# A change to a kernel

A Trainium2 kernel in raw Bass for eight cores. Each change is traced through the code before it is run; then its result is given, and at the end why.

## The inputs

From the reference program:

~~~python
D_MODEL = 1024
BATCH = 4
SEQ = 4096
DEPTH = 1
PLE_DIM = 256
HEAD_DIM = 64
DILATED_CFG = ((128, 1), (512, 4), (2048, 16))
N_GROUPS = 3
HEADS_PER_GROUP = 8
ATT_HEADS = N_GROUPS * HEADS_PER_GROUP
ATT_QKV = ATT_HEADS * HEAD_DIM
ATT_OUT = HEADS_PER_GROUP * HEAD_DIM
ROT_DIM = HEAD_DIM // 4
ROPE_THETA = 500000.0
GLA_HEADS = 4
GLA_DK = 128
GLA_DV = 256
GLA_KEY = GLA_HEADS * GLA_DK
GLA_VAL = GLA_HEADS * GLA_DV
GLA_GATE_RANK = 16
GLA_TAU = 16.0
GLA_CHUNK = 64
EPS = 1e-6
IN_SPLITS = (ATT_QKV, ATT_QKV, ATT_QKV, ATT_OUT,
             GLA_KEY, GLA_KEY, GLA_VAL, GLA_GATE_RANK, GLA_VAL,
             D_MODEL, D_MODEL)
IN_COLS = sum(IN_SPLITS)
def setup_inputs(seed: int = 0) -> dict:
    key = jax.random.key(seed)
    ks = jax.random.split(key, 18)
    f32 = jnp.float32
    def nrm(k, shape, fan_in):
        return jax.random.normal(k, shape, f32) * (fan_in ** -0.5)
    def gain(k, shape):
        return 1.0 + 0.1 * jax.random.normal(k, shape, f32)
    return {
        "x": jax.random.normal(ks[0], (BATCH, SEQ, D_MODEL), f32),
        "p": jax.random.normal(ks[1], (DEPTH, BATCH, SEQ, PLE_DIM), f32),
        "positions": jnp.broadcast_to(jnp.arange(SEQ, dtype=jnp.int32), (BATCH, SEQ)),
        "norm_g": gain(ks[2], (DEPTH, D_MODEL)),
        "w_in": nrm(ks[3], (DEPTH, D_MODEL, IN_COLS), D_MODEL),
        "qk_norm_q": gain(ks[4], (DEPTH, HEAD_DIM)),
        "qk_norm_k": gain(ks[5], (DEPTH, HEAD_DIM)),
        "gla_gate_w2": nrm(ks[6], (DEPTH, GLA_GATE_RANK, GLA_KEY), GLA_GATE_RANK),
        "gla_gate_b": 0.1 * jax.random.normal(ks[7], (DEPTH, GLA_KEY), f32),
        "gla_norm_g": gain(ks[8], (DEPTH, GLA_DV)),
        "w_att_proj": nrm(ks[9], (DEPTH, ATT_OUT, D_MODEL), ATT_OUT),
        "w_gla_proj": nrm(ks[10], (DEPTH, GLA_VAL, D_MODEL), GLA_VAL),
        "w_out": nrm(ks[11], (DEPTH, D_MODEL, D_MODEL), D_MODEL),
        "ple_norm_g": gain(ks[12], (DEPTH, D_MODEL)),
        "w_ple_gate": nrm(ks[13], (DEPTH, D_MODEL, D_MODEL), D_MODEL),
        "w_ple": nrm(ks[14], (DEPTH, PLE_DIM, D_MODEL), PLE_DIM),
    }
~~~

## The kernel

This version passes the check below. Parts that the changes do not touch are left out, as marked.

~~~python
import numpy as np
import ml_dtypes
import concourse.bass as bass
import concourse.mybir as mybir
from concourse.bass_utils import run_bass_kernel_spmd
F32 = mybir.dt.float32
BF16 = mybir.dt.bfloat16
I32 = mybir.dt.int32
AF = mybir.ActivationFunctionType
ALU = mybir.AluOpType
AX = mybir.AxisListType
NPBF = ml_dtypes.bfloat16
D = 1024
T = 2048
NT = T // 128
# ... lines 16 to 37 left out
        self.d, self.gidx, self.r, self.B, self.halo = d, gidx, r, B, halo
# ... lines 39 to 41 left out
        self.J = B - 16 // d
        self.kt, self.vt, self.qt = tile, tile + 1, tile + 2
        self.prev_halo = False
def _schedule():
    blocks, NB = _blocks()
# ... lines 47 to 49 left out
        for (r, B, halo, bid) in blocks[d]:
# ... lines 51 to 59 left out
GRP, NB = _schedule()
ALLB = [b for g in GRP for b in g]
# ... lines 62 to 64 left out
for _b in ALLB:
    FREED_BY[_b.kt] = ("k_free", _b.n + 1)
    FREED_BY[_b.vt] = ("v_free", _b.n + 1)
# ... lines 68 to 84 stand in the diff
        cols = ((0, C_QA + gi * 512, 512), (512, C_KA + gi * 512, 512), (1024, C_VA + gi * 512, 512))
# ... lines 86 to 91 stand in the diff
    def __init__(self, nc):
# ... lines 93 to 96 left out
        self.banks = [nc.alloc_psum_tensor("bank%d" % i, [128, 512], F32).ap() for i in range(8)]
        self.bankb = [b.bitcast(BF16) for b in self.banks]
# ... lines 99 to 104 left out
        self.pT_d = din("pT", [256, T], F32)
# ... lines 106 to 114 left out
        self.w_in = din("w_in", [D, 10256], F32)
# ... lines 116 to 123 left out
    def alloc(self, name, shape, dt):
        nbytes = int(np.prod(shape[1:])) * (4 if dt in (F32, I32) else 2)
        off = (self.top + 63) // 64 * 64
        self.top = off + nbytes
        assert self.top <= 229344, ("SBUF overflow", self.top)
        self.count += 1
        return self.nc.alloc_sbuf_tensor_at("%s_%d" % (name, self.count), list(shape), dt, offset=off).ap()
    def ring(self, name, n, shape, dt):
        return [self.alloc(name, shape, dt) for _ in range(n)]
    def sbuf(self):
        self.top = 16512
        self.cbf = self.alloc("cbf", [128, 13 * 128], BF16)
        self.ident = self.cbf[:, 0:128]
# ... lines 137 to 151 stand in the diff
        XBASE = self.top
        self.wbuf = self.ring("wbuf", 2, [128, 8, 1536], BF16)
        XW = self.top
        self.cosg = self.alloc("cosg", [128, NB, 2, 16], F32)
        self.sing = self.alloc("sing", [128, NB, 2, 16], F32)
        XA = self.top
# ... lines 158 to 164 stand in the diff
        self.top = base
        self.stg1 = self.ring("stg", 3, [128, 512], F32)
        self.xt = self.ring("xt", 6, [128, D], F32)
# ... lines 168 to 179 left out
        self.top = base
        self.stg2 = self.ring("stg", 4, [128, 512], F32)
        self.ost = self.ring("ost", 3, [128, 2, 260], BF16)
# ... lines 183 to 191 left out
        self.qT = self.ring("qT", 4, [128, 4, 128], BF16)
        self.kT = self.ring("kT", 5, [128, 4, 128], BF16)
# ... lines 194 to 197 left out
    def sbuf_gla(self, base):
        self.top = base
        self.ubT = self.alloc("ubT", [128, 8, T], BF16)
# ... lines 201 to 212 left out
        self.lgl = [vb[:, c, 1024:1536] for c in (3, 4, 5)]
# ... lines 214 to 216 left out
        self.ktk = [gb[:, 4 * i:4 * i + 4, 1296:1424] for i in range(2)]
# ... lines 218 to 221 left out
        self.ss3 = self.alloc("ss", [128, 4], F32)
# ... lines 223 to 234 stand in the diff
        self.stg4 = self.ring("stg", 4, [128, 8, 128], F32)
# ... lines 236 to 259 stand in the diff
SIGNALS = (
# ... lines 261 to 263 left out
    "v_one", "k_mm", "v_mm", "q_mm", "k_free", "v_free", "q_free", "sqk", "sqq", "ssq", "lnv", "rs", "rt1", "rt2",
    "gtab", "rot", "tr", "kT", "qT", "scores", "ex", "pv", "pvA_out", "pvB_out", "rl", "uab", "ua_tr", "ua", "w2_cast", "gprod",
    "st_out0", "st_out1", "st_out2", "nat_in0", "nat_in1", "nat_in2",
# ... lines 267 to 275 stand in the diff
    sp = nc.sync
    for dst, src in ((m.cbf, m.cbf_d), (m.trif, m.trif_d), (m.ngT, m.ng_d), (m.pngT, m.png_d), (m.gqb, m.gq_d),
                     (m.gkb, m.gk_d), (m.gqk, m.gqk_d), (m.gnb, m.gn_d), (m.w2aug, m.w2_d)):
        sp.dma_start(out=dst, in_=src).then_inc(s["const_in"], 16)
    sp.dma_start(out=m.posi, in_=m.posb).then_inc(s["pos_in"], 16)
    sp.dma_start(out=m.invt, in_=m.invf).then_inc(s["pos_in"], 16)
# ... lines 282 to 288 left out
        sp.dma_start(out=m.stg3[c % 2], in_=m.w_in[c * 128:(c + 1) * 128, C_VG:C_VG + 1024]).then_inc(
            s["wv_in%d" % (c % 2)], 16)
# ... lines 291 to 293 left out
def sp_norm(nc, m, s):
    sp = nc.sync
# ... lines 296 to 298 left out
        sp.dma_start(out=m.xt[j % 6], in_=m.xs[j * 128:(j + 1) * 128, :]).then_inc(s["x_in%d" % (j % 6)], 16)
    x_load(0)
    x_load(1)
    for j in range(32):
        if j + 2 < 32:
            x_load(j + 2)
        if j < 24:
            if j >= 3:
                sp.wait_ge(s["w1_cast"], j - 2)
            b, o, c0, w, c = FIRST_STEPS[j]
            sp.dma_start(out=m.stg1[j % 3][:, 0:w], in_=m.w_in[c * 128:(c + 1) * 128, c0:c0 + w]).then_inc(
                s["w1_in%d" % (j % 3)], 16)
def sp_attention(nc, m, s):
    sp = nc.sync
# ... lines 313 to 321 stand in the diff
                    sp.wait_ge(s["st_out%d" % k], 16 * len(range(k, 32, 3)))
            if b.J >= 3:
                sp.wait_ge(s["pv"], 4 * (32 + b.J - 3) + 4)
# ... lines 325 to 327 left out
        if c is not None and c.d != 1:
            sp.wait_ge(s["pvA_out"], c.m + 1)
            sp.wait_ge(s["pvB_out"], c.m + 1)
# ... lines 331 to 357 stand in the diff
    for fc in range(1, 8):
        steps += [("fc", fc, p) for p in range(4)]
# ... lines 360 to 365 stand in the diff
def merge_on_dve(step):
    return step[0] == "fc" and FC_PART[step[2]][2]
MERGE_DVE = [sum(1 for x in MERGE_STEPS[:k] if merge_on_dve(x)) for k in range(len(MERGE_STEPS) + 1)]
MERGE_ACT = [k - MERGE_DVE[k] for k in range(len(MERGE_STEPS) + 1)]
# ... lines 370 to 374 left out
def sp_merge(nc, m, s):
    sp = nc.sync
# ... lines 377 to 384 stand in the diff
            else:
                sp.wait_ge(s["m_casta"], MERGE_ACT[k - 3])
        st = m.stg4[k % 4]
        if step[0] == "fc":
            src, nch = srcs[step[2]]
            fc = step[1]
# ... lines 391 to 410 stand in the diff
        sp.dma_start(out=m.xt5[J % 3], in_=m.xs[T + J * 128:T + (J + 1) * 128, :]).then_inc(s["xr_in%d" % (J % 3)], 16)
# ... lines 412 to 430 left out
        pv = m.bankb[j % 4][:, 0:1024].rearrange("p (c t) -> p c t", t=128)
# ... lines 432 to 434 left out
def pe_attention(nc, m, s):
# ... lines 436 to 438 left out
    def project(b, tile, col, done):
        W = m.wbuf[b.gidx % 2][:, :, col:col + 512]
# ... lines 441 to 443 left out
        for c in range(8):
            mm = pe.matmul(m.banks[tile % 3], lhsT=m.hsrc(b.L0, 128, b.d, c), rhs=W[:, c, :], start=(c == 0), stop=(c == 7))
        mm.then_inc(s[done], 1)
    def transposes(b):
        pvw = m.bankb[3].rearrange("p (w c t) -> p w c t", w=2, t=128)
        if b.n >= 1:
# ... lines 450 to 457 stand in the diff
            for c in range(4):
                t = pe.transpose(out=pvw[:, w, c, :], in_=flat[:, c * 128:(c + 1) * 128], identity=m.ident)
        t.then_inc(s["tr"], 1)
    def out_transposes(e):
# ... lines 462 to 468 stand in the diff
            pe.wait_ge(s["ua"], e.J)
        for k in range(4):
            t = pe.transpose(out=pvt[:, k, :], in_=flat[:, k * 128:(k + 1) * 128], identity=m.ident)
        t.then_inc(s["ua_tr"], 1)
    def scores(b, st):
        call = 2 * b.m + st
        msk = m.mask4h if b.prev_halo else m.mask4
        kT, pkT, qT = m.kT[b.n % 5], m.kT[(b.n - 1) % 5], m.qT[b.m % 4]
# ... lines 477 to 495 left out
        J = b.J
# ... lines 497 to 504 left out
    def pv(b, st, which):
        e = 4 * b.m + 2 * st + which
        V, pV, PT = m.V[b.n % 7], m.V[(b.n - 1) % 7], m.PT[e % 4]
        bank = m.banks[6 + st]
# ... lines 509 to 513 left out
        for pi in range(2):
# ... lines 515 to 518 left out
            mm = pe.matmul(reg, lhsT=PT[:, (2 * pi + 1) * 128:(2 * pi + 2) * 128], rhs=V[:, h, :], start=False, stop=True,
# ... lines 520 to 534 stand in the diff
            pv(c, 0, 0)
            pv(c, 0, 1)
# ... lines 537 to 551 stand in the diff
    pe = nc.tensor
    pe.wait_ge(s["w2_cast"], 72)
# ... lines 554 to 573 left out
        pe.matmul(m.banks[5], lhsT=m.glr[j % 3], rhs=m.w2aug, start=True, stop=True).then_inc(s["lgt_ps"], 1)
# ... lines 575 to 607 left out
        for half in range(2):
# ... lines 609 to 615 left out
        tv = m.bankb[3][:, 0:512].rearrange("p (h t) -> p h t", t=128)
# ... lines 617 to 681 left out
    for k, (tg, which, fc) in enumerate(Z_TILES):
        W = m.Wzg if which == "g" else m.Wza
# ... lines 684 to 689 left out
def pe_merge(nc, m, s):
    pe = nc.tensor
    pe.wait_ge(s["z_out"], 48)
    for it in range(32):
# ... lines 694 to 700 left out
        for p, (poff, src, nk, goff) in enumerate(((0, m.uaT, 4, 4), (12, m.ubT, 8, 20))):
# ... lines 702 to 708 left out
            if it >= 2:
                pe.wait_ge(s["sg"], 2 * (it - 2) + p + 1)
# ... lines 711 to 759 stand in the diff
    act.wait_ge(s["const_in"], 144)
    for k, dst in enumerate((m.sinT, m.cosT)):
# ... lines 762 to 769 left out
def act_norm(nc, m, s):
    act = nc.scalar
    def stats(j):
        col = m.ss1[:, j:j + 1]
        act.wait_ge(s["x_in%d" % (j % 6)], 16 * (j // 6 + 1))
        if j >= 1:
            act.wait_ge(s["x_sq"], j)
        act.activation(out=m.junk, in_=m.xt[j % 6], func=AF.Square, accum_out=col).then_inc(s["x_sq"], 1)
        act.wait_ge(s["x_sq"], j + 1)
        act.activation(out=col, in_=col, func=AF.Sqrt, scale=1.0 / D, bias=EPS).then_inc(s["x_root"], 1)
    stats(0)
    stats(1)
    for j in range(32):
        if j + 2 < 32:
            stats(j + 2)
        if j % 2 == 0:
            act.wait_ge(s["x_tr"], j + 1)
            dst = (m.hTh if j < 16 else m.hTo)[:, :, (j % 16) * 128:(j % 16 + 1) * 128]
            pv = m.bankb[j % 4][:, 0:1024].rearrange("p (c t) -> p c t", t=128)
            act.activation(out=dst, in_=pv, func=AF.Copy).then_inc(s["hT_act"], 1)
def act_attention(nc, m, s):
# ... lines 791 to 793 left out
    act.wait_ge(s["w1_cast"], 24)
# ... lines 795 to 802 stand in the diff
        if k >= 2:
            act.wait_ge(s[TILE_DONE[k - 2][0]], TILE_DONE[k - 2][1])
# ... lines 805 to 811 stand in the diff
            inverse_root(own_before.n + own_before.m + 1)
        own_before = a if a is not None and not a.halo else None
        if a is not None:
            act.wait_ge(s["k_mm"], a.n + 1)
            if a.n + a.m >= 2:
                act.wait_ge(s["ssq"], a.n + a.m - 1)
            act.activation(out=m.sqs[(a.n + a.m) % 2], in_=m.banks[a.kt % 3], func=AF.Square, scale=0.125).then_inc(
# ... lines 819 to 821 left out
        if a is not None:
# ... lines 823 to 826 left out
            act.activation(out=m.V[a.n % 7][:, :, 0:64], in_=m.banks[a.vt % 3].rearrange("p (h e) -> p h e", e=64),
                           func=AF.Copy).then_inc(s["v_free"], 1)
        if c is not None and c.d != 1:
            act.wait_ge(s["pv"], 4 * c.m + 4)
# ... lines 831 to 858 stand in the diff
            act.activation(out=m.sqs[(a.n + a.m + 1) % 2], in_=m.banks[a.qt % 3], func=AF.Square, scale=0.125).then_inc(
                s["sqq"], 1)
# ... lines 861 to 863 left out
    for which in range(2):
# ... lines 865 to 905 left out
        for half in range(2):
# ... lines 907 to 916 left out
        J = j - 16
# ... lines 918 to 962 left out
def act_merge(nc, m, s):
# ... lines 964 to 966 left out
    def casts(ks):
        for k in ks:
# ... lines 969 to 972 left out
            st = m.stg4[k % 4]
            if step[0] == "fc":
                nch, off, _ = FC_PART[step[2]]
                fc = step[1]
                if fc >= 3:
                    act.wait_ge(s["y_ps"], 8 * (fc - 2))
                act.activation(out=m.wfc[fc % 3][:, off:off + nch, :], in_=st[:, 0:nch, :], func=AF.Copy).then_inc(
# ... lines 980 to 986 stand in the diff
            else:
                act.activation(out=dst, in_=flat, func=AF.Copy).then_inc(s["m_casta"], 1)
# ... lines 989 to 998 left out
def act_final(nc, m, s):
# ... lines 1000 to 1029 stand in the diff
    v.tensor_copy(out=m.posf, in_=m.posi).then_inc(s["posf"], 1)
# ... lines 1031 to 1057 left out
    v.tensor_tensor(out=m.gprod, in0=m.gqk[:, 0:1], in1=m.gqk[:, 1:2], op=ALU.mult).then_inc(s["gprod"], 1)
    v.wait_ge(s["table"], 2)
    for w, gain in enumerate((m.gkb, m.gqb)):
        for half in range(2):
# ... lines 1062 to 1068 left out
def dve_norm(nc, m, s):
    v = nc.vector
    v.wait_ge(s["const_in"], 144)
    def normalise(j):
        col = m.ss1[:, j:j + 1]
        v.wait_ge(s["x_root"], j + 1)
        v.reciprocal(out=col, in_=col).then_inc(s["x_rec"], 1)
        v.wait_ge(s["x_rec"], j + 1)
        if j >= 4:
            v.wait_ge(s["x_tr"], j - 3)
        v.tensor_scalar(out=m.xn[j % 4], in0=m.xt[j % 6], scalar1=col, scalar2=None, op0=ALU.mult).then_inc(s["xn"], 1)
    def cast(k):
        _, o, c0, w, c = FIRST_STEPS[k]
# ... lines 1082 to 1086 left out
    for j in range(32):
# ... lines 1088 to 1091 left out
        if j % 2 == 1:
            v.wait_ge(s["x_tr"], j + 1)
            dst = (m.hTh if j < 16 else m.hTo)[:, :, (j % 16) * 128:(j % 16 + 1) * 128]
            pv = m.bankb[j % 4][:, 0:1024].rearrange("p (c t) -> p c t", t=128)
            v.tensor_copy(out=dst, in_=pv).then_inc(s["hT_dve"], 1)
        if 1 <= j <= 24:
            cast(j - 1)
# ... lines 1099 to 1116 stand in the diff
            v.wait_ge(s["rt2"], n - 1)
        if n >= 3:
            v.wait_ge(s["tr"], n - 2)
        v.tensor_tensor(out=m.t16[n % 2][:, w], in0=bank[:, :, 0:16], in1=m.rs[x].to_broadcast([128, 8, 16]), op=ALU.mult)
        v.tensor_tensor(out=m.kqn[n % 3][:, w, :, 16:64], in0=bank[:, :, 16:64], in1=m.rs[x].to_broadcast([128, 8, 48]),
                        op=ALU.mult).then_inc(s[done], 1)
    def rotary(a):
        nw = 1 if a.halo else 2
        t = m.t16[a.n % 2][:, 0:nw]
        swapped = t.rearrange("p w h (a b) -> p w h a b", a=2)[:, :, :, 1::-1, :]
        cb = m.cosg[:, a.n, 0:nw].unsqueeze(2).to_broadcast([128, nw, 8, 16])
        v.wait_ge(s["k_free"], a.n + 1)
        if not a.halo:
            v.wait_ge(s["q_free"], a.m + 1)
        if a.n >= 1:
            v.wait_ge(s["rot"], a.n)
        v.tensor_tensor(out=m.rt1[:, 0:nw], in0=t, in1=cb, op=ALU.mult).then_inc(s["rt1"], 1)
        sb = m.sing[:, a.n, 0:nw].unsqueeze(2).to_broadcast([128, nw, 8, 16])
        v.tensor_tensor(out=m.rt2[:, 0:nw].rearrange("p w h (a b) -> p w h a b", a=2), in0=swapped,
                        in1=sb.rearrange("p w h (a b) -> p w h a b", a=2), op=ALU.mult).then_inc(s["rt2"], 1)
        v.wait_ge(s["rt1"], a.n + 1)
        v.wait_ge(s["rt2"], a.n + 1)
        v.tensor_tensor(out=m.kqn[a.n % 3][:, 0:nw, :, 0:16], in0=m.rt1[:, 0:nw], in1=m.rt2[:, 0:nw], op=ALU.add).then_inc(
            s["rot"], 1)
    def merged(c, st):
        J = c.J
        b4 = m.banks[6 + st][:, 0:260].rearrange("p (h e) -> p h e", e=65)
        v.wait_ge(s["pv"], 4 * c.m + 2 * st + 2)
        if J >= 1:
            v.wait_ge(s["uab"], 2 * J + st - 1)
        v.reciprocal(out=m.rl[st], in_=b4[:, :, 64]).then_inc(s["rl"], 1)
        v.wait_ge(s["rl"], 2 * J + st + 1)
        if J >= 2:
            v.wait_ge(s["ua_tr"], J - 1)
# ... lines 1151 to 1186 stand in the diff
    v.wait_ge(s["v_mm"], NB)
    v.wait_ge(s["pv"], 192)
    v.wait_ge(s["ua"], 16)
# ... lines 1190 to 1226 left out
        v.tensor_copy(out=m.ktk[j % 2], in_=m.bankb[3][:, 0:512].rearrange("p (h t) -> p h t", t=128)).then_inc(s["ktk"], 1)
# ... lines 1228 to 1235 left out
    def chunk_b(j):
        J = j - 16
# ... lines 1238 to 1253 left out
        if J >= 0:
            v.wait_ge(s["ors"], J + 1)
            if J >= 2:
                v.wait_ge(s["ub_ps"], J - 1)
            for h in range(4):
# ... lines 1259 to 1269 stand in the diff
    v = nc.vector
    v.wait_ge(s["ubT"], 16)
    v.wait_ge(s["ub_ps"], 16)
    v.wait_ge(s["kv_ps"], 62)
    v.wait_ge(s["o_ps"], 32)
# ... lines 1275 to 1285 stand in the diff
        v.tensor_tensor(out=dst, in0=dst, in1=m.sz[k % 2], op=ALU.mult).then_inc(s["z_out"], 1)
# ... lines 1287 to 1309 left out
        v.tensor_tensor(out=m.y1[it % 2], in0=B[0], in1=m.sg[0], op=ALU.mult).then_inc(s["y1"], 1)
# ... lines 1311 to 1319 left out
def dve_final(nc, m, s):
    v = nc.vector
    v.wait_ge(s["y_ps"], 64)
# ... lines 1323 to 1366 stand in the diff
    pool.wait_ge(s["x_sq"], 32)
# ... lines 1368 to 1372 left out
    for J in range(NT):
# ... lines 1374 to 1390 left out
    ident = np.eye(128, dtype=np.float32)
# ... lines 1392 to 1403 left out
    blocks, NB = _blocks()
    half = 8
# ... lines 1406 to 1424 left out
    for core in range(8):
# ... lines 1426 to 1452 left out
    for core in range(8):
# ... lines 1454 to 1456 left out
~~~

## The check

Each version is built for the chip and then run in the instruction-level simulator with its race detector on. The run must end, and the outputs must be finite and agree with the reference within bounds. A version can fail by a data race, a semaphore race, a deadlock, NaN or inf, wrong values, a read of memory that it has not written, or a refusal by the build. The simulator fills memory that was never written with NaN and refuses most reads of bytes that still belong to an earlier tile.

## Change 1, to the kernel above

~~~diff
--- before.py
+++ after.py
@@ -68,17 +68,18 @@
     if not _b.halo:
         FREED_BY[_b.qt] = ("q_free", _b.m + 1)
 TILE_DONE = [FREED_BY[_t] for _b in ALLB for _t in ([_b.kt] if _b.halo else [_b.kt, _b.qt])]
-def n_iter(g):
-    return len(GRP[g]) + 3
+GROUP_START = [0, len(GRP[0]), len(GRP[0]) + len(GRP[1]), NB]
 def iterations():
-    for g in range(3):
-        L = GRP[g]
-        for i in range(n_iter(g) + (1 if g == 2 else 0)):
-            a = L[i] if i < len(L) else None
-            b = L[i - 2] if 0 <= i - 2 < len(L) else None
-            c = L[i - 3] if 0 <= i - 3 < len(L) and not L[i - 3].halo else None
-            e = L[i - 4] if 0 <= i - 4 < len(L) and g == 2 and not L[i - 4].halo else None
-            yield g, i, a, b, c, e
+    for i in range(NB + 4):
+        a = ALLB[i] if i < NB else None
+        b = ALLB[i - 2] if 0 <= i - 2 < NB else None
+        c = ALLB[i - 3] if 0 <= i - 3 < NB and not ALLB[i - 3].halo else None
+        e = ALLB[i - 4] if i - 4 >= GROUP_START[2] and not ALLB[i - 4].halo else None
+        yield i, a, b, c, e
+def weight_steps(i):
+    g = 0 if i < GROUP_START[1] else 1 if i < GROUP_START[2] else 2
+    k = i - GROUP_START[g]
+    return range(24 * g + min(2 * k, 24), 24 * g + min(2 * k + 2, 24))
 def group_steps(g):
     if g < 2:
         gi = GROUPS[g + 1][1]
@@ -86,6 +87,7 @@
     else:
         cols = ((0, C_QG, 512), (512, C_KG, 512), (1024, C_GLR, 16))
     return [((g + 1) % 2, o, c0, w, c) for (o, c0, w) in cols for c in range(8)]
+NEXT_STEPS = [x for g in range(3) for x in group_steps(g)]
 FIRST_STEPS = [(0, o, c0, 512, c) for (o, c0) in ((0, C_QA + 1024), (512, C_KA + 1024), (1024, C_VA + 1024))
                for c in range(8)]
 class Memory:
@@ -137,15 +139,21 @@
         self.tri = self.cbf[:, 4 * 128:5 * 128]
         self.mask4 = self.cbf[:, 5 * 128:9 * 128]
         self.mask4h = self.cbf[:, 9 * 128:13 * 128]
-        self.trif = self.alloc("trif", [128, 128], F32)
         self.ngT = self.alloc("ngT", [128, 8], F32)
         self.pngT = self.alloc("pngT", [128, 8], F32)
+        dead = self.top
+        self.trif = self.alloc("trif", [128, 128], F32)
         self.gqb = self.alloc("gqb", [128, 64], F32)
         self.gkb = self.alloc("gkb", [128, 64], F32)
         self.gnb = self.alloc("gnb", [128, 256], F32)
         self.w2aug = self.alloc("w2aug", [32, 512], F32)
         self.gqk = self.alloc("gqk", [128, 2], F32)
         self.gprod = self.alloc("gprod", [128, 1], F32)
+        end = self.top
+        self.top = dead
+        self.pTb = [self.alloc("pTb", [128, T], BF16)]
+        assert self.top <= end
+        self.top = end
         self.hTo = self.alloc("hTo", [128, 8, T], BF16)
         self.hTh = self.alloc("hTh", [128, 8, T], BF16)
         self.uaT = self.alloc("uaT", [128, 4, T], BF16)
@@ -158,7 +166,7 @@
         self.sbuf_norm(XA)
         self.sbuf_attention(XA)
         X3 = self.sbuf_gla(XW)
-        self.sbuf_z(XBASE)
+        self.sbuf_z()
         self.sbuf_merge(XBASE, XW, X3)
         self.sbuf_final(XBASE, X3)
     def sbuf_norm(self, base):
@@ -223,12 +231,12 @@
         self.junk3 = self.alloc("junk", [128, 256], BF16)
         self.ubb = self.ring("ubb", 2, [128, 1024], BF16)
         return X3
-    def sbuf_z(self, base):
-        self.top = base
-        self.stgz = self.ring("stg", 3, [128, 1024], F32)
-        self.Wzg = self.alloc("Wzg", [128, 8, 1024], BF16)
-        self.Wza = self.alloc("Wza", [128, 8, 512], BF16)
-        self.sz = self.ring("sz", 2, [128, 512], F32)
+    def sbuf_z(self):
+        flat = self.hTh.rearrange("p c t -> p (c t)")
+        self.Wzg = flat[:, 0:8192].rearrange("p (c n) -> p c n", c=8)
+        self.Wza = flat[:, 8192:12288].rearrange("p (c n) -> p c n", c=8)
+        stage = flat[:, 12288:16384].bitcast(F32)
+        self.stgz = [stage[:, 0:1024], stage[:, 1024:2048]]
     def sbuf_merge(self, base, limit, X3):
         self.yT = self.hTh
         self.top = base
@@ -236,24 +244,29 @@
         self.wfc = self.ring("wfc", 3, [128, 28, 128], BF16)
         self.sg = self.ring("sg", 2, [128, 512], F32)
         self.y1 = self.ring("yb", 2, [128, 512], F32)
+        self.sz = self.y1
         assert self.top <= limit
         self.top = X3
         self.Wo = self.alloc("Wo", [128, 8, 1024], BF16)
         self.Wpg = self.alloc("Wpg", [128, 8, 1024], BF16)
         self.Wpl = self.alloc("Wpl", [128, 2, 1024], BF16)
+        self.pTb.append(self.alloc("pTb", [128, T], BF16))
     def sbuf_final(self, base, limit):
+        first = self.hTo.rearrange("p c t -> p (c t)").bitcast(F32)
+        second = self.ubT.rearrange("p c t -> p (c t)").bitcast(F32)
+        self.x1 = [(first if J < 8 else second)[:, (J % 8) * 1024:(J % 8 + 1) * 1024] for J in range(NT)]
+        third = self.uaT.rearrange("p c t -> p (c t)")
         self.top = base
-        self.stg5 = self.ring("stg", 3, [128, 1024], F32)
-        self.pTb = self.alloc("pTb", [128, 2, T], BF16)
+        fourth = self.alloc("xnT", [128, 8192], BF16)
+        self.xnT = [(third if J < 8 else fourth)[:, (J % 8) * 1024:(J % 8 + 1) * 1024].rearrange("p (c t) -> p c t", t=128)
+                    for J in range(NT)]
         self.xt5 = self.ring("xr", 3, [128, D], F32)
-        self.x1 = self.ring("xo", 3, [128, D], F32)
-        self.xn5 = self.ring("xm", 3, [128, D], BF16)
-        self.xnT = self.ring("xnT", 2, [128, 8, 128], BF16)
-        self.sg5 = self.ring("sgp", 2, [128, D], F32)
         self.o5 = self.ring("of", 2, [128, D], F32)
+        self.xn5 = self.ring("xm", 2, [128, D], BF16)
         self.junk5 = self.alloc("junk", [128, D], BF16)
         self.ss5 = self.alloc("ss", [128, NT], F32)
-        assert self.top <= limit
+        self.sg5 = self.xt5[0:2]
+        assert self.top <= limit, (self.top, limit)
     def hsrc(self, L0, n, step, c):
         src, s = (self.hTh, L0) if L0 < T else (self.hTo, L0 - T)
         return src[:, c, s:s + (n - 1) * step + 1:step]
@@ -267,9 +280,9 @@
     "wv_in0", "wv_in1", "wv_cast", "s_zero", "glr_ps", "glr", "lgt_ps", "ef", "sp", "lgh", "lgl", "k_ps", "q_ps",
     "cum_ps", "ek", "eq", "v_ps", "vg", "ktT", "qtT", "kt_ps", "ktk", "att_ps", "am", "o_ps", "kv_ps", "stmp", "Sb", "Sf",
     "osq", "oln", "ors", "ubb", "ub_ps", "ubT",
-    "z_in0", "z_in1", "z_in2", "z_cast", "z_ps", "sz", "z_out",
+    "z_in0", "z_in1", "z_cast", "z_ps", "sz", "z_out",
     "m_in0", "m_in1", "m_in2", "m_in3", "m_castd", "m_casta", "y_ps", "sg", "y1", "y2", "yT",
-    "f_in0", "f_in1", "f_in2", "f_cast", "xr_in0", "xr_in1", "xr_in2", "o_mm", "x1", "f_sq", "f_root", "f_rec", "xm",
+    "xr_in0", "xr_in1", "xr_in2", "o_mm", "x1", "f_sq", "f_root", "f_rec", "xm",
     "f_tr", "xnT", "ple_mm", "pg_mm", "sg5", "sg5m", "of", "out_st0", "out_st1",
 )
 def sp_program(nc, m, s):
@@ -313,9 +326,7 @@
     sp.wait_ge(s["xn"], 32)
     sp.wait_ge(s["w1_cast"], 24)
     sp.wait_ge(s["x_tr"], 32)
-    step = 0
-    for g, i, a, b, c, e in iterations():
-        steps = group_steps(g)
+    for i, a, b, c, e in iterations():
         if b is not None and b.d == 1 and not b.halo:
             if b.J == 0:
                 for k in range(3):
@@ -331,27 +342,25 @@
             row0 = (512 * c.J + c.r) if c.d == 4 else c.r
             sp.dma_start(out=m.scr[c.d][row0:row0 + 127 * c.d + 1:c.d, :],
                          in_=m.ost[c.m % 3].rearrange("p b e -> p (b e)")).then_inc(s["st_out%d" % (c.m % 3)], 16)
-        for k in range(2 * i, min(2 * i + 2, len(steps))):
-            _, o, c0, w, cc = steps[k]
+        for step in weight_steps(i):
+            _, o, c0, w, cc = NEXT_STEPS[step]
             if step >= 4:
                 sp.wait_ge(s["w2_cast"], step - 3)
             sp.dma_start(out=m.stg2[step % 4][:, 0:w], in_=m.w_in[cc * 128:(cc + 1) * 128, c0:c0 + w]).then_inc(
                 s["w2_in%d" % (step % 4)], 16)
-            step += 1
 Z_STEPS = [("g", c) for c in range(8)] + [("a", c) for c in range(8)]
 def sp_z(nc, m, s):
     sp = nc.sync
     for k, (which, c) in enumerate(Z_STEPS):
         if k == 0:
-            sp.wait_ge(s["v_ps"], 64)
-            sp.wait_ge(s["ktk"], 32)
-            sp.wait_ge(s["kv_ps"], 62)
-            sp.wait_ge(s["ub_ps"], 16)
-        if k >= 3:
-            sp.wait_ge(s["z_cast"], k - 2)
+            sp.wait_ge(s["v_ps"], 32)
+            sp.wait_ge(s["k_ps"], 16)
+            sp.wait_ge(s["glr_ps"], 17)
+        if k >= 2:
+            sp.wait_ge(s["z_cast"], k - 1)
         c0, w = (C_ZG, 1024) if which == "g" else (C_ZA, 512)
-        sp.dma_start(out=m.stgz[k % 3][:, 0:w], in_=m.w_in[c * 128:(c + 1) * 128, c0:c0 + w]).then_inc(
-            s["z_in%d" % (k % 3)], 16)
+        sp.dma_start(out=m.stgz[k % 2][:, 0:w], in_=m.w_in[c * 128:(c + 1) * 128, c0:c0 + w]).then_inc(
+            s["z_in%d" % (k % 2)], 16)
 def merge_steps():
     later = [("Wo", c) for c in range(8)] + [("Wpg", c) for c in range(8)] + [("Wpl", c) for c in range(2)]
     steps = [("fc", 0, p) for p in range(4)]
@@ -360,6 +369,7 @@
         steps += [("big",) + x for x in later[:3]]
         later = later[3:]
     steps += [("big",) + x for x in later]
+    steps += [("big", "pT", x) for x in range(4)]
     return steps
 MERGE_STEPS = merge_steps()
 FC_PART = ((4, 0, False), (8, 4, True), (8, 12, False), (8, 20, True))
@@ -377,8 +387,11 @@
     srcs = ((m.w_pa, 4), (m.w_in[:, C_GA:C_GA + 1024], 8), (m.w_pb, 8), (m.w_in[:, C_GB:C_GB + 1024], 8))
     for k, step in enumerate(MERGE_STEPS):
         if k == 0:
-            sp.wait_ge(s["z_cast"], 16)
-            sp.wait_ge(s["z_ps"], 48)
+            sp.wait_ge(s["v_ps"], 64)
+            sp.wait_ge(s["ktk"], 32)
+            sp.wait_ge(s["kv_ps"], 62)
+            sp.wait_ge(s["o_ps"], 32)
+            sp.wait_ge(s["lgl"], 32)
         if k >= 4:
             if merge_on_dve(MERGE_STEPS[k - 4]):
                 sp.wait_ge(s["m_castd"], MERGE_DVE[k - 3])
@@ -391,20 +404,21 @@
             sp.dma_start(out=st[:, 0:nch, :],
                          in_=src.rearrange("(c p) n -> p c n", p=128)[:, :, fc * 128:(fc + 1) * 128]).then_inc(
                 s["m_in%d" % (k % 4)], 16)
+        elif step[1] == "pT":
+            c, h = step[2] // 2, step[2] % 2
+            sp.dma_start(out=st.rearrange("p a b -> p (a b)"),
+                         in_=m.pT_d[c * 128:(c + 1) * 128, h * 1024:(h + 1) * 1024]).then_inc(s["m_in%d" % (k % 4)], 16)
         else:
             src = {"Wo": m.w_out, "Wpg": m.w_pg, "Wpl": m.w_ple}[step[1]]
             c = step[2]
             sp.dma_start(out=st.rearrange("p a b -> p (a b)"), in_=src[c * 128:(c + 1) * 128, :]).then_inc(
                 s["m_in%d" % (k % 4)], 16)
-F_STEPS = [(c, h) for c in range(2) for h in range(2)]
 def sp_final(nc, m, s):
     sp = nc.sync
     sp.wait_ge(s["yT"], 32)
-    for k, (c, h) in enumerate(F_STEPS):
-        if k >= 3:
-            sp.wait_ge(s["f_cast"], k - 2)
-        sp.dma_start(out=m.stg5[k % 3], in_=m.pT_d[c * 128:(c + 1) * 128, h * 1024:(h + 1) * 1024]).then_inc(
-            s["f_in%d" % (k % 3)], 16)
+    sp.wait_ge(s["y_ps"], 64)
+    sp.wait_ge(s["m_castd"], MERGE_DVE[-1])
+    sp.wait_ge(s["m_casta"], MERGE_ACT[-1])
     for J in range(NT):
         if J >= 3:
             sp.wait_ge(s["x1"], 2 * (J - 2))
@@ -450,8 +464,8 @@
             pe.wait_ge(s["kT"], b.n)
         if b.m >= 1:
             pe.wait_ge(s["qT"], b.m)
-        if b.d == 1 and b.J >= 2:
-            pe.wait_ge(s["ua"], b.J - 1)
+        if b.d == 1 and b.J >= 3:
+            pe.wait_ge(s["ua"], b.J - 2)
         pe.wait_ge(s["rot"], b.n + 1)
         for w in range(1 if b.halo else 2):
             flat = m.kqn[b.n % 3][:, w].rearrange("p h e -> p (h e)")
@@ -462,7 +476,7 @@
         pvt = m.bankb[3][:, 0:512].rearrange("p (c t) -> p c t", t=128)
         flat = m.uab[e.J % 2].rearrange("p h e -> p (h e)")
         pe.wait_ge(s["uab"], 2 * e.J + 2)
-        last = GRP[2][min(e.J + 2, 16)]
+        last = GRP[2][min(e.J + 3, 16)]
         pe.wait_ge(s["kT"], last.n + 1)
         pe.wait_ge(s["qT"], last.m + 1)
         if e.J >= 1:
@@ -520,15 +534,17 @@
                            skip_group_check=True)
         mm.then_inc(s["pv"], 1)
     pe.wait_ge(s["v_one"], 7)
-    steps_done = 0
-    for g, i, a, b, c, e in iterations():
-        if i == 0 and g > 0:
-            steps_done += len(group_steps(g - 1))
-            pe.wait_ge(s["w2_cast"], steps_done)
+    for i, a, b, c, e in iterations():
+        if i in GROUP_START[1:3]:
+            pe.wait_ge(s["w2_cast"], 24 * GROUP_START.index(i))
         if c is not None:
             scores(c, 0)
+        if b is not None:
+            transposes(b)
         if a is not None:
             project(a, a.kt, 512, "k_mm")
+        if e is not None:
+            out_transposes(e)
         if c is not None:
             if c.d == 1:
                 others(c, 0)
@@ -537,15 +553,11 @@
             scores(c, 1)
         if a is not None:
             project(a, a.vt, 1024, "v_mm")
-        if e is not None:
-            out_transposes(e)
         if c is not None:
             if c.d == 1:
                 others(c, 1)
             pv(c, 1, 0)
             pv(c, 1, 1)
-        if b is not None:
-            transposes(b)
         if a is not None and not a.halo:
             project(a, a.qt, 0, "q_mm")
 def pe_gla(nc, m, s):
@@ -711,49 +723,52 @@
             for c in range(8):
                 mm = pe.matmul(B[2 * p + 1], lhsT=wt[:, goff + c, :], rhs=m.hTo[:, c, tok], start=(c == 0), stop=(c == 7))
             mm.then_inc(s["y_ps"], 1)
-FINAL_BANK = {"o": (0, 1), "t": 2, "p": (3, 4), "g": (5, 6)}
 def pe_final(nc, m, s):
     pe = nc.tensor
     pe.wait_ge(s["yT"], 32)
     pe.wait_ge(s["m_casta"], MERGE_ACT[-1])
-    pe.wait_ge(s["f_cast"], 4)
     def out_proj(J):
         for half in range(2):
-            if J >= 1:
-                pe.wait_ge(s["x1"], 2 * (J - 1) + half + 1)
+            if J >= 2:
+                pe.wait_ge(s["x1"], 2 * (J - 2) + half + 1)
             for c in range(8):
-                mm = pe.matmul(m.banks[half], lhsT=m.yT[:, c, J * 128:(J + 1) * 128],
+                mm = pe.matmul(m.banks[2 * (J % 2) + half], lhsT=m.yT[:, c, J * 128:(J + 1) * 128],
                                rhs=m.Wo[:, c, half * 512:(half + 1) * 512], start=(c == 0), stop=(c == 7))
             mm.then_inc(s["o_mm"], 1)
     def transposes(J):
         pe.wait_ge(s["xm"], J + 1)
-        if J >= 1:
-            pe.wait_ge(s["xnT"], J)
-        tv = m.bankb[2].rearrange("p (c t) -> p c t", t=128)
+        if J >= 2:
+            pe.wait_ge(s["xnT"], J - 1)
+        tv = m.bankb[4 + J % 2].rearrange("p (c t) -> p c t", t=128)
         for c in range(8):
-            t = pe.transpose(out=tv[:, c, :], in_=m.xn5[J % 3][:, c * 128:(c + 1) * 128], identity=m.ident)
+            t = pe.transpose(out=tv[:, c, :], in_=m.xn5[J % 2][:, c * 128:(c + 1) * 128], identity=m.ident)
         t.then_inc(s["f_tr"], 1)
-    def gate(J):
+    def ple(J):
         for half in range(2):
-            if J >= 1:
-                pe.wait_ge(s["sg5m"], 2 * (J - 1) + half + 1)
+            if J >= 2:
+                pe.wait_ge(s["sg5m"], 2 * (J - 2) + half + 1)
             for c in range(2):
-                mm = pe.matmul(m.banks[3 + half], lhsT=m.pTb[:, c, J * 128:(J + 1) * 128],
+                mm = pe.matmul(m.banks[4 * (J % 2) + half], lhsT=m.pTb[c][:, J * 128:(J + 1) * 128],
                                rhs=m.Wpl[:, c, half * 512:(half + 1) * 512], start=(c == 0), stop=(c == 1))
             mm.then_inc(s["ple_mm"], 1)
+    def gate(J):
         pe.wait_ge(s["xnT"], J + 1)
         for half in range(2):
-            if J >= 1:
-                pe.wait_ge(s["sg5"], 2 * (J - 1) + half + 1)
+            if J >= 2:
+                pe.wait_ge(s["sg5"], 2 * (J - 2) + half + 1)
             for c in range(8):
-                mm = pe.matmul(m.banks[5 + half], lhsT=m.xnT[J % 2][:, c, :],
+                mm = pe.matmul(m.banks[4 * (J % 2) + 2 + half], lhsT=m.xnT[J][:, c, :],
                                rhs=m.Wpg[:, c, half * 512:(half + 1) * 512], start=(c == 0), stop=(c == 7))
             mm.then_inc(s["pg_mm"], 1)
-    out_proj(0)
+    for J in range(NT + 2):
+        if J < NT:
+            out_proj(J)
+        if J >= 2:
+            transposes(J - 2)
+    pe.wait_ge(s["x1"], 32)
+    pe.wait_ge(s["xnT"], 16)
     for J in range(NT):
-        if J + 1 < NT:
-            out_proj(J + 1)
-        transposes(J)
+        ple(J)
         gate(J)
 def act_program(nc, m, s):
     act = nc.scalar
@@ -795,8 +810,6 @@
     act.wait_ge(s["x_sq"], 32)
     act.wait_ge(s["x_root"], 32)
     act.wait_ge(s["v_one"], 7)
-    act.wait_ge(s["gprod"], 1)
-    cast = 0
     own_before = None
     def inverse_root(k):
         act.wait_ge(s["ssq"], k + 1)
@@ -805,7 +818,18 @@
         act.activation(out=m.rs[k % 2], in_=m.ssq[k % 2], func=AF.Ln, bias=EPS).then_inc(s["lnv"], 1)
         act.wait_ge(s["lnv"], k + 1)
         act.activation(out=m.rs[k % 2], in_=m.rs[k % 2], func=AF.Exp, scale=-0.5).then_inc(s["rs"], 1)
-    for g, i, a, b, c, e in iterations():
+    def weights(i):
+        for k in weight_steps(i):
+            buf, o, c0, w, cc = NEXT_STEPS[k]
+            act.wait_ge(s["w2_in%d" % (k % 4)], 16 * (k // 4 + 1))
+            if k in (24, 48):
+                first = GRP[k // 24][0]
+                act.wait_ge(s["k_mm"], first.n)
+                act.wait_ge(s["v_mm"], first.n)
+                act.wait_ge(s["q_mm"], first.m)
+            act.activation(out=m.wbuf[buf][:, cc, o:o + w], in_=m.stg2[k % 4][:, 0:w], func=AF.Copy,
+                           scale=m.ngT[:, cc:cc + 1]).then_inc(s["w2_cast"], 1)
+    for i, a, b, c, e in iterations():
         if c is not None:
             act_exp(nc, m, s, c, 0)
         if own_before is not None:
@@ -831,28 +855,7 @@
             if c.m >= 3:
                 act.wait_ge(s["st_out%d" % (c.m % 3)], 16 * (c.m // 3))
             act.activation(out=m.ost[c.m % 3][:, 1, :], in_=m.banks[7][:, 0:260], func=AF.Copy).then_inc(s["pvB_out"], 1)
-        if b is not None and not b.halo:
-            pvw = m.bankb[3].rearrange("p (w c t) -> p w c t", w=2, t=128)
-            act.wait_ge(s["tr"], b.n + 1)
-            act.wait_ge(s["kT"], b.n + 1)
-            if b.m >= 4:
-                act.wait_ge(s["scores"], 2 * (b.m - 3))
-            act.activation(out=m.qT[b.m % 4], in_=pvw[:, 1], func=AF.Copy, scale=m.gprod).then_inc(s["qT"], 1)
-        steps = group_steps(g)
-        for k in range(2 * i - 2, min(2 * i, len(steps))):
-            if k < 0:
-                continue
-            buf, o, c0, w, cc = steps[k]
-            act.wait_ge(s["w2_in%d" % (cast % 4)], 16 * (cast // 4 + 1))
-            if k == 0:
-                first = GRP[g][0]
-                if first.n >= 1:
-                    act.wait_ge(s["k_mm"], first.n)
-                    act.wait_ge(s["v_mm"], first.n)
-                    act.wait_ge(s["q_mm"], first.m)
-            act.activation(out=m.wbuf[buf][:, cc, o:o + w], in_=m.stg2[cast % 4][:, 0:w], func=AF.Copy,
-                           scale=m.ngT[:, cc:cc + 1]).then_inc(s["w2_cast"], 1)
-            cast += 1
+        weights(i)
         if a is not None and not a.halo:
             act.wait_ge(s["q_mm"], a.m + 1)
             act.wait_ge(s["ssq"], a.n + a.m)
@@ -980,7 +983,10 @@
                     s["m_casta"], 1)
                 continue
             flat = st.rearrange("p a b -> p (a b)")
-            dst = {"Wo": m.Wo, "Wpg": m.Wpg, "Wpl": m.Wpl}[step[1]][:, step[2], :]
+            if step[1] == "pT":
+                dst = m.pTb[step[2] // 2][:, (step[2] % 2) * 1024:(step[2] % 2 + 1) * 1024]
+            else:
+                dst = {"Wo": m.Wo, "Wpg": m.Wpg, "Wpl": m.Wpl}[step[1]][:, step[2], :]
             if step[1] == "Wpg":
                 act.activation(out=dst, in_=flat, func=AF.Copy, scale=m.pngT[:, step[2]:step[2] + 1]).then_inc(
                     s["m_casta"], 1)
@@ -1000,30 +1006,31 @@
     act = nc.scalar
     act.wait_ge(s["yT"], 32)
     act.wait_ge(s["y_ps"], 64)
-    act.wait_ge(s["f_cast"], 4)
+    act.wait_ge(s["m_casta"], MERGE_ACT[-1])
+    act.wait_ge(s["m_castd"], MERGE_DVE[-1])
     def stats(J):
         col = m.ss5[:, J:J + 1]
         act.wait_ge(s["x1"], 2 * J + 2)
         if J >= 1:
             act.wait_ge(s["f_sq"], J)
-        act.activation(out=m.junk5, in_=m.x1[J % 3], func=AF.Square, accum_out=col).then_inc(s["f_sq"], 1)
+        act.activation(out=m.junk5, in_=m.x1[J], func=AF.Square, accum_out=col).then_inc(s["f_sq"], 1)
         act.wait_ge(s["f_sq"], J + 1)
         act.activation(out=col, in_=col, func=AF.Sqrt, scale=1.0 / D, bias=EPS).then_inc(s["f_root"], 1)
-    stats(0)
+    for J in range(NT + 2):
+        if J < NT:
+            stats(J)
+        if J >= 2:
+            act.wait_ge(s["f_tr"], J - 1)
+            tv = m.bankb[4 + J % 2].rearrange("p (c t) -> p c t", t=128)
+            act.activation(out=m.xnT[J - 2], in_=tv, func=AF.Copy).then_inc(s["xnT"], 1)
+    act.wait_ge(s["x1"], 32)
     for J in range(NT):
-        act.wait_ge(s["f_tr"], J + 1)
-        if J >= 2:
-            act.wait_ge(s["pg_mm"], 2 * (J - 1))
-        tv = m.bankb[2].rearrange("p (c t) -> p c t", t=128)
-        act.activation(out=m.xnT[J % 2], in_=tv, func=AF.Copy).then_inc(s["xnT"], 1)
-        if J + 1 < NT:
-            stats(J + 1)
         for half in range(2):
             hc = slice(half * 512, (half + 1) * 512)
             act.wait_ge(s["pg_mm"], 2 * J + half + 1)
             if J >= 2:
                 act.wait_ge(s["of"], 2 * (J - 2) + half + 1)
-            act.activation(out=m.sg5[J % 2][:, hc], in_=m.banks[5 + half], func=AF.Sigmoid).then_inc(s["sg5"], 1)
+            act.activation(out=m.sg5[J % 2][:, hc], in_=m.banks[4 * (J % 2) + 2 + half], func=AF.Sigmoid).then_inc(s["sg5"], 1)
 def dve_program(nc, m, s):
     v = nc.vector
     v.wait_ge(s["pos_in"], 32)
@@ -1099,18 +1106,21 @@
 def dve_attention(nc, m, s):
     v = nc.vector
     v.wait_ge(s["gtab"], 1)
+    v.wait_ge(s["gprod"], 1)
     v.wait_ge(s["x_sq"], 32)
     v.wait_ge(s["x_tr"], 32)
     v.wait_ge(s["xn"], 32)
     v.wait_ge(s["w1_cast"], 24)
-    def norm_tile(n_tile, sq_sem, sq_count, tile, n, w, done):
-        bank = m.banks[tile % 3].rearrange("p (h e) -> p h e", e=64)
+    def sums(n_tile, sq_sem, sq_count):
         x = n_tile % 2
         v.wait_ge(s[sq_sem], sq_count)
         if n_tile >= 2:
             v.wait_ge(s["lnv"], n_tile - 1)
         v.tensor_reduce(out=m.ssq[x], in_=m.sqs[x].rearrange("p (h e) -> p h e", e=64), axis=AX.X, op=ALU.add).then_inc(
             s["ssq"], 1)
+    def norm_tile(n_tile, tile, n, w, done):
+        bank = m.banks[tile % 3].rearrange("p (h e) -> p h e", e=64)
+        x = n_tile % 2
         v.wait_ge(s["rs"], n_tile + 1)
         if n >= 2:
             v.wait_ge(s["rt1"], n - 1)
@@ -1151,36 +1161,44 @@
         v.tensor_tensor(out=m.uab[J % 2][:, 4 * st:4 * st + 4, :], in0=b4[:, :, 0:64],
                         in1=m.rl[st].to_broadcast([128, 4, 64]), op=ALU.mult).then_inc(s["uab"], 1)
     own_before = None
-    for g, i, a, b, c, e in iterations():
-        if own_before is not None:
-            p = own_before
-            norm_tile(p.n + p.m + 1, "sqq", p.m + 1, p.qt, p.n, 1, "q_free")
-            rotary(p)
+    for i, a, b, c, e in iterations():
+        p = own_before
         own_before = a if a is not None and not a.halo else None
-        if c is not None:
-            if c.d != 1:
-                v.wait_ge(s["pv"], 4 * c.m + 2)
-                if c.m >= 3:
-                    v.wait_ge(s["st_out%d" % (c.m % 3)], 16 * (c.m // 3))
-                v.tensor_copy(out=m.ost[c.m % 3][:, 0, :], in_=m.banks[6][:, 0:260]).then_inc(s["pvA_out"], 1)
-            else:
-                merged(c, 0)
-        if a is not None:
-            norm_tile(a.n + a.m, "sqk", a.n + 1, a.kt, a.n, 0, "k_free")
-            if a.halo:
-                rotary(a)
-        if e is not None:
-            v.wait_ge(s["ua_tr"], e.J + 1)
-            pvt = m.bankb[3][:, 0:512].rearrange("p (c t) -> p c t", t=128)
-            v.tensor_copy(out=m.uaT[:, :, e.J * 128:(e.J + 1) * 128], in_=pvt).then_inc(s["ua"], 1)
-        if c is not None and c.d == 1:
-            merged(c, 1)
+        if p is not None:
+            sums(p.n + p.m + 1, "sqq", p.m + 1)
         if b is not None:
             pvw = m.bankb[3].rearrange("p (w c t) -> p w c t", w=2, t=128)
             v.wait_ge(s["tr"], b.n + 1)
             if b.n >= 5 and OWN_THROUGH[b.n - 4]:
                 v.wait_ge(s["scores"], 2 * OWN_THROUGH[b.n - 4])
             v.tensor_copy(out=m.kT[b.n % 5], in_=pvw[:, 0]).then_inc(s["kT"], 1)
+            if not b.halo:
+                if b.m >= 4:
+                    v.wait_ge(s["scores"], 2 * (b.m - 3))
+                v.tensor_scalar(out=m.qT[b.m % 4], in0=pvw[:, 1], scalar1=m.gprod, scalar2=None, op0=ALU.mult).then_inc(
+                    s["qT"], 1)
+        if p is not None:
+            norm_tile(p.n + p.m + 1, p.qt, p.n, 1, "q_free")
+            rotary(p)
+        if a is not None:
+            sums(a.n + a.m, "sqk", a.n + 1)
+        if e is not None:
+            v.wait_ge(s["ua_tr"], e.J + 1)
+            pvt = m.bankb[3][:, 0:512].rearrange("p (c t) -> p c t", t=128)
+            v.tensor_copy(out=m.uaT[:, :, e.J * 128:(e.J + 1) * 128], in_=pvt).then_inc(s["ua"], 1)
+        if c is not None and c.d != 1:
+            v.wait_ge(s["pv"], 4 * c.m + 2)
+            if c.m >= 3:
+                v.wait_ge(s["st_out%d" % (c.m % 3)], 16 * (c.m // 3))
+            v.tensor_copy(out=m.ost[c.m % 3][:, 0, :], in_=m.banks[6][:, 0:260]).then_inc(s["pvA_out"], 1)
+        elif c is not None:
+            merged(c, 0)
+        if a is not None:
+            norm_tile(a.n + a.m, a.kt, a.n, 0, "k_free")
+            if a.halo:
+                rotary(a)
+        if c is not None and c.d == 1:
+            merged(c, 1)
 def dve_gla(nc, m, s):
     v = nc.vector
     v.wait_ge(s["w2_cast"], 72)
@@ -1259,11 +1277,22 @@
                 v.scalar_tensor_tensor(out=m.ubb[J % 2][:, h * 256:(h + 1) * 256],
                                        in0=m.banks[6 + h // 2][:, (h % 2) * 256:(h % 2 + 1) * 256],
                                        scalar=m.ss3[:, h:h + 1], in1=m.gnb, op0=ALU.mult, op1=ALU.mult).then_inc(s["ubb"], 1)
+    def z_cast(k):
+        which, c = Z_STEPS[k]
+        W, w = (m.Wzg, 1024) if which == "g" else (m.Wza, 512)
+        v.wait_ge(s["z_in%d" % (k % 2)], 16 * (k // 2 + 1))
+        v.tensor_scalar(out=W[:, c, :], in0=m.stgz[k % 2][:, 0:w], scalar1=m.ngT[:, c:c + 1], scalar2=None,
+                        op0=ALU.mult).then_inc(s["z_cast"], 1)
     v.wait_ge(s["s_zero"], 5)
     gate_b(0)
     chunk_a(0)
     for j in range(32):
         chunk_b(j)
+        if j >= 18:
+            z_cast(j - 18)
+        if j == 31:
+            z_cast(14)
+            z_cast(15)
         if j + 1 < 32:
             chunk_a(j + 1)
 def dve_z(nc, m, s):
@@ -1275,11 +1304,6 @@
     v.wait_ge(s["ktk"], 32)
     v.wait_ge(s["am"], 16)
     v.wait_ge(s["lgl"], 32)
-    for k, (which, c) in enumerate(Z_STEPS):
-        W, w = (m.Wzg, 1024) if which == "g" else (m.Wza, 512)
-        v.wait_ge(s["z_in%d" % (k % 3)], 16 * (k // 3 + 1))
-        v.tensor_scalar(out=W[:, c, :], in0=m.stgz[k % 3][:, 0:w], scalar1=m.ngT[:, c:c + 1], scalar2=None,
-                        op0=ALU.mult).then_inc(s["z_cast"], 1)
     for k, (tg, which, fc) in enumerate(Z_TILES):
         dst = (m.ubT if which == "g" else m.uaT)[:, fc, tg * 512:(tg + 1) * 512]
         v.wait_ge(s["sz"], k + 1)
@@ -1323,44 +1347,32 @@
     v.wait_ge(s["m_casta"], MERGE_ACT[-1])
     v.wait_ge(s["m_castd"], MERGE_DVE[-1])
     v.wait_ge(s["yT"], 32)
-    for k, (c, h) in enumerate(F_STEPS):
-        v.wait_ge(s["f_in%d" % (k % 3)], 16 * (k // 3 + 1))
-        v.tensor_copy(out=m.pTb[:, c, h * 1024:(h + 1) * 1024], in_=m.stg5[k % 3]).then_inc(s["f_cast"], 1)
-    def residual(J):
+    for J in range(NT):
         for half in range(2):
             hc = slice(half * 512, (half + 1) * 512)
             v.wait_ge(s["o_mm"], 2 * J + half + 1)
             v.wait_ge(s["xr_in%d" % (J % 3)], 16 * (J // 3 + 1))
-            if J >= 3:
-                v.wait_ge(s["of"], 2 * (J - 3) + 2)
-                v.wait_ge(s["xm"], J - 2)
-                v.wait_ge(s["f_sq"], J - 2)
-            v.tensor_tensor(out=m.x1[J % 3][:, hc], in0=m.banks[half], in1=m.xt5[J % 3][:, hc], op=ALU.add).then_inc(
-                s["x1"], 1)
-    def normalise(J):
+            v.tensor_tensor(out=m.x1[J][:, hc], in0=m.banks[2 * (J % 2) + half], in1=m.xt5[J % 3][:, hc],
+                            op=ALU.add).then_inc(s["x1"], 1)
         col = m.ss5[:, J:J + 1]
+        v.wait_ge(s["x1"], 2 * J + 2)
         v.wait_ge(s["f_root"], J + 1)
         v.reciprocal(out=col, in_=col).then_inc(s["f_rec"], 1)
         v.wait_ge(s["f_rec"], J + 1)
-        if J >= 3:
-            v.wait_ge(s["f_tr"], J - 2)
-        v.tensor_scalar(out=m.xn5[J % 3], in0=m.x1[J % 3], scalar1=col, scalar2=None, op0=ALU.mult).then_inc(s["xm"], 1)
-    residual(0)
-    normalise(0)
+        if J >= 2:
+            v.wait_ge(s["f_tr"], J - 1)
+        v.tensor_scalar(out=m.xn5[J % 2], in0=m.x1[J], scalar1=col, scalar2=None, op0=ALU.mult).then_inc(s["xm"], 1)
     for J in range(NT):
-        if J + 1 < NT:
-            residual(J + 1)
-            normalise(J + 1)
         for half in range(2):
             hc = slice(half * 512, (half + 1) * 512)
             sg = m.sg5[J % 2][:, hc]
             v.wait_ge(s["sg5"], 2 * J + half + 1)
             v.wait_ge(s["ple_mm"], 2 * J + half + 1)
-            v.tensor_tensor(out=sg, in0=m.banks[3 + half], in1=sg, op=ALU.mult).then_inc(s["sg5m"], 1)
+            v.tensor_tensor(out=sg, in0=m.banks[4 * (J % 2) + half], in1=sg, op=ALU.mult).then_inc(s["sg5m"], 1)
             v.wait_ge(s["sg5m"], 2 * J + half + 1)
             if J >= 2:
                 v.wait_ge(s["out_st%d" % (J % 2)], 16 * (J // 2))
-            v.tensor_tensor(out=m.o5[J % 2][:, hc], in0=sg, in1=m.x1[J % 3][:, hc], op=ALU.add).then_inc(s["of"], 1)
+            v.tensor_tensor(out=m.o5[J % 2][:, hc], in0=sg, in1=m.x1[J][:, hc], op=ALU.add).then_inc(s["of"], 1)
 def pool_program(nc, m, s):
     pool = nc.gpsimd
     pool.wait_ge(s["xn"], 32)
~~~

### Trace

1. The diff in order.
 - `iterations()` runs as one stream over ALLB. `weight_steps` and `NEXT_STEPS` replace the per-group counts.
 - `pTb[0]` overlays trif..w2aug.
 - Wzg, Wza and a two-slot stgz move into hTh. sz becomes y1.
 - A second pTb follows Wpl.
 - x1 moves into hTo and ubT, xnT into uaT and XBASE, and sg5 onto xt5.
 - Semaphores z_in2, f_in* and f_cast go.
 - SP: sp_z and sp_merge get new start waits, and pT loads join MERGE_STEPS.
 - PE attention is reordered. The qT copy moves from ACT to DVE.
 - DVE splits `sums` from `norm_tile`. `z_cast` moves into the GLA loop.
 - The final stage splits into two phases with new banks.

2. Space, in bytes. From 16512, cbf ends at 19840, ngT at 19872, and pngT (from 19904) at 19936 = dead. trif starts at 19968, gqb at 20480, gkb at 20736, gnb at 20992, w2aug at 22016 to 24064, gqk to 24072, gprod at 24128 to 24132. pTb[0] is 19968..24064, so `self.top <= end` holds and gprod is untouched. hTo 24192..56960, hTh ..89728, uaT ..106112 = XBASE, wbuf ..155264 = XW, ubT ..188032. Wo, Wpg, Wpl and pTb add 16384+16384+4096+4096 = 40960. If X3 directly follows ubT, the top is 228992, 352 under 229344. The line that sets X3 is left out. Final scratch adds 16384+12288+8192+4096+2048+64 = 43072 and ends at 149184, below ubT, so x1's second half is not overlaid.

3. Weights. With halo blocks for each residue the groups hold 32, 20 and 17 blocks. `weight_steps` gives 24 steps in the first 12 trips of each: i=0 gives 0,1; i=11 gives 22,23; i=32 gives 24,25; i=63 gives 70,71. Step 24 writes wbuf[0], which group 0 read; ACT waits k_mm, v_mm >= first.n and q_mm >= first.m. PE at i=32 waits w2_cast 24 and at i=52 waits 48, both cast long before. Could ACT's cast, now in the same trip as the load, lock with SP? pvB_out is issued by ACT just before `weights(i)`, and of this trip's ACT work DVE's pvA_out needs only what comes earlier in it (ex of `act_exp(c, 0)`, rs of the previous q, sqk). No cycle.

4. Bank 3. `transposes(b)` waits kT b.n, qT b.m and, for J>=3, ua J-2. The preceding out transpose, a trip earlier, has e.J = b.J-3, whose ua count is b.J-2. `out_transposes(e)` in the same trip follows block J=e.J+2, index e.J+3 of GRP[2], exactly `min(e.J + 3, 16)`. At the end, e.J=14 and 15 clamp to 16. In attention all of bank 3's readers are now DVE, so ACT no longer meets it there. The qT copy has PSUM in0 and an SBUF fp32 scalar, legal on VectorE, and DVE waits gprod.

5. DVE order against PE and ACT. In trip i, DVE first takes `sums` of the previous q (sqq from trip i-1), then kT and qT (tr from this trip). That tr needs rot of block i-2, finished by trip i-1. Where block i-1 is not a halo, PE's `project` of q needs q_free of block i-1, which DVE gives after kT using rs from ACT's start of the trip. ACT's a-side ssq comes from `sums(a)`, which follows that norm and needs sqk, hence k_mm, which PE issues right after the transposes. The wait `tr >= n-2` for kqn reuse is met by PE trip i-1. `ssq[x]` reuse waits lnv n_tile-1, that is tile n_tile-2. Does `merged(c, 1)` standing behind `norm_tile(a.kt)` lock? `norm_tile(a.kt)` does not need that merge, so it does not.

6. Group boundary for scr. At b.J==0 SP waits all three st_out totals. b is index 53, i=55; the last d=4 store is for index 51 at i=54, already issued. The d=1 halo supplies the gap.

7. hTh staging. 8192+4096+4096 = 16384 bf16, all of hTh; the stage is 2048 fp32, two slots of 1024. SP starts on v_ps 32, k_ps 16, glr_ps 17. v_ps totals 64 for 32 chunks, so 32 covers the 16 halo chunks. The Trainium skill's TensorE page states that matmuls complete in program order, so earlier attention reads are done too. Slot reuse: step k waits z_cast k-1, the cast of k-2; z_in counts 16*(k//2+1). Casts run at j=18..31 for 0..13, then 14 and 15: sixteen. PE inside GLA needs none of them.

8. Lost guard. z_cast 16 used to follow the waits at the head of dve_z (`ubT` 16 and others); now it precedes them. A z matmul could then reach a bank ACT still reads for ubT unless pe_z waits for itself. The head of pe_z is left out, so this cannot be decided. The PSUM page reports such a same-bank meeting as an error. DVE's own read of ubT still follows `v.wait_ge(s["ubT"], 16)`.

9. sp_merge now starts after v_ps 64, ktk 32, kv_ps 62, o_ps 32, lgl 32. stg4 occupies the first 16384 bytes of wbuf[0]: value weights, lgh views and lgl views, whose PE reads precede those counts. wfc, sg and y1 are written by ACT or DVE after the z stage. sz on y1: ACT fills it after z_ps, past all GLA matmuls, and merge's y1 writes follow z_out 48 through y_ps and sg. y1 ends at 46080 of wbuf's 49152.

10. pT. Four loads of [128,1024] fit st's 1024 fp32. ACT casts count in MERGE_ACT because `merge_on_dve` takes only "fc". trif, gnb and w2aug had their last readers in GLA. The callers of `casts` are partly left out; PE waits MERGE_ACT[-1].

11. Final phase 1. out_proj uses banks 0..3, with x1 2*(J-2)+half+1 for reuse. Transposes use 4 and 5: PE writes J-2 in bank 4+J%2, and ACT reads the same parity at f_tr J-1. At J=2: PE out_proj(2), then transposes(0) after xm 1; DVE trip 2 writes xn5[0] after f_tr 1. At J=17 PE transposes 15. No cycle. hTo, ubT and uaT are overwritten after y_ps 64; xt5 over wfc likewise; junk5 over sg and y1 after yT 32; xnT's second half over stg4 after both cast totals.

12. Phase 2. PE waits x1 32 and xnT 16. ple uses 0,1 or 4,5 and gate 2,3 or 6,7, reuse guarded by sg5m and sg5 of J-2. sg5 on xt5 is written after x1 32, past every xt5 read. SP's load loop would lock if it also carried output stores waiting on `of`; the printed part has only loads, and the lines after it are left out.

13. Forecast: no printed line leads to a failure. The riskiest new access is the DMA into hTh during GLA, closed by `sp.wait_ge(s["v_ps"], 32)` with glr_ps 17. What doubt remains lies with step 8's PSUM banks and the 352-byte margin. A pass is expected.

Verdict before the run: it passes the check (chance of passing: 73 in 100).

### Result

The version passed the check. It also gave the right result on a Trainium2 chip.

## Why change 1 passed

A near version failed with a data race:

~~~text
PsumBankConflict: PSUM bank conflict (core 0): DVE READ(bank3) and the earlier Activation READ(bank3) both use PSUM bank 3, partitions 0-31, and nothing orders them: the earlier instruction is Activation instruction #104 and engine DVE is only synchronized with Activation instructions through #100.
Prior Instruction I-12255 : ACT Activation out=[dt.bfloat16@qT_69_111_set:[[512, 128], [1, 512]]] in=[dt.bfloat16@bank3_set+512:[[1024, 128], [1, 512]], 0, dt.float32@gprod_10_52_set:[[1, 128], [1, 1]], 0] func=ActivationFunctionType.Copy  update:S[s_qT]++1
[cut]
~~~

From that version to this one:

~~~diff
--- before.py
+++ after.py
@@ -811,5 +811,4 @@
     act.wait_ge(s["x_root"], 32)
     act.wait_ge(s["v_one"], 7)
-    act.wait_ge(s["gprod"], 1)
     own_before = None
     def inverse_root(k):
@@ -837,10 +836,4 @@
             inverse_root(own_before.n + own_before.m + 1)
         own_before = a if a is not None and not a.halo else None
-        if b is not None and not b.halo:
-            pvw = m.bankb[3].rearrange("p (w c t) -> p w c t", w=2, t=128)
-            act.wait_ge(s["tr"], b.n + 1)
-            if b.m >= 4:
-                act.wait_ge(s["scores"], 2 * (b.m - 3))
-            act.activation(out=m.qT[b.m % 4], in_=pvw[:, 1], func=AF.Copy, scale=m.gprod).then_inc(s["qT"], 1)
         if a is not None:
             act.wait_ge(s["k_mm"], a.n + 1)
@@ -1114,4 +1107,5 @@
     v = nc.vector
     v.wait_ge(s["gtab"], 1)
+    v.wait_ge(s["gprod"], 1)
     v.wait_ge(s["x_sq"], 32)
     v.wait_ge(s["x_tr"], 32)
@@ -1179,4 +1173,9 @@
                 v.wait_ge(s["scores"], 2 * OWN_THROUGH[b.n - 4])
             v.tensor_copy(out=m.kT[b.n % 5], in_=pvw[:, 0]).then_inc(s["kT"], 1)
+            if not b.halo:
+                if b.m >= 4:
+                    v.wait_ge(s["scores"], 2 * (b.m - 3))
+                v.tensor_scalar(out=m.qT[b.m % 4], in0=pvw[:, 1], scalar1=m.gprod, scalar2=None, op0=ALU.mult).then_inc(
+                    s["qT"], 1)
         if p is not None:
             norm_tile(p.n + p.m + 1, p.qt, p.n, 1, "q_free")
~~~

The easiest place to break was bank 3 in attention. `transposes(b)` puts the k and q transposes into one bank under a single `tr` count, so the two copies out become ready together. Here DVE does both. `v.wait_ge(s["tr"], b.n + 1)` precedes the kT copy, and `v.tensor_scalar(out=m.qT[b.m % 4], in0=pvw[:, 1], ...)` follows it on the same engine. PE rewrites the bank only after `kT`, `qT` and, where needed, `ua`.

The near version left the qT copy on ACT, waiting for `tr` but not `kT`. The message names that ACT read (`qT_69_111` from `bank3_set+512`, `update:S[s_qT]`) against a DVE read of bank3; the message does not print that DVE read, but it is the kT copy of the same block: PE's next writes to the bank wait for `qT`, so any later DVE read of the bank is ordered behind the ACT copy. The kernel before the change also copied on ACT, protected by `act.wait_ge(s["kT"], b.n + 1)`.

The deciding rule is in the message and on the Trainium skill's PSUM page: two engines may not touch one bank and quadrant at once, two reads included. For the moved copy the diff also adds `v.wait_ge(s["gprod"], 1)` on DVE.

The trace in hindsight. The forecast was right. Step 4 decided it: it saw that all readers of bank 3 in attention were now DVE, recounted the `ua` and `kT` bounds (out transpose `e.J` pairs with index `e.J + 3`), and checked the DVE operand and `gprod`. It did not say that a lone `tr` wait on ACT would race with the kT copy, which is what the near run shows.

Recounted: bytes to 228992 (if X3 directly follows ubT) and 149184, steps 24, 48 and 70,71, b index 53 at i=55, sixteen z casts.

The pass shows that none of the doubts left open leads to a failure: X3 and the 352-byte margin in step 2, the head of `pe_z` in step 8, the `casts` callers in step 10 and the end of `sp_final` in step 12. All rested on left-out lines.

To carry over. When transposes for two copies share one PSUM bank and one completion count, check that the copies out are on one engine or that one waits for the other. Two reads from different engines conflict even at different columns.
